# A change to a kernel

A Trainium2 kernel in raw Bass for eight cores. Each change is traced through the code before it is run; then its result is given, and at the end why.

## The inputs

From the reference program:

~~~python
D_MODEL = 2048
BATCH = 4
SEQ = 2048
DEPTH = 1
DEC_BATCH = 128
DEC_SEQ = 4
GLA_HEADS = 4
GLA_DK_TOTAL = D_MODEL // 2
GLA_DV_TOTAL = D_MODEL
GLA_DK = GLA_DK_TOTAL // GLA_HEADS
GLA_DV = GLA_DV_TOTAL // GLA_HEADS
GLA_GATE_RANK = 16
GLA_GATE_TAU = 16.0
GLA_CHUNK = 16
CONV_CHANNELS = D_MODEL
CONV_WIDTH = 31
D_FF = 4 * D_MODEL
NORM_EPS = 1e-6
IN_SPLIT = (GLA_DK_TOTAL, GLA_DK_TOTAL, GLA_DV_TOTAL, GLA_DV_TOTAL, GLA_GATE_RANK,
            CONV_CHANNELS, CONV_CHANNELS, D_MODEL, D_MODEL)
D_IN = sum(IN_SPLIT)
def setup_inputs(seed: int = 0) -> dict:
    key = jax.random.key(seed)
    ks = jax.random.split(key, 24)
    nrm = jax.random.normal
    f32 = jnp.float32
    L = DEPTH
    return {
        "x_prompt": nrm(ks[0], (BATCH, SEQ, D_MODEL), f32),
        "x_sample": nrm(ks[1], (DEC_BATCH, DEC_SEQ, D_MODEL), f32),
        "state_gla": 2.0 * nrm(ks[2], (L, DEC_BATCH, GLA_HEADS, GLA_DK, GLA_DV), f32),
        "state_conv": 0.5 * nrm(ks[3], (L, DEC_BATCH, CONV_WIDTH - 1, CONV_CHANNELS), f32),
        "w_in": nrm(ks[4], (L, D_MODEL, D_IN), f32) * D_MODEL ** -0.5,
        "w_a2": nrm(ks[5], (L, GLA_GATE_RANK, GLA_DK_TOTAL), f32) * GLA_GATE_RANK ** -0.5,
        "b_a": 0.1 * nrm(ks[6], (L, GLA_DK_TOTAL), f32),
        "g_gla_norm": 1.0 + 0.1 * nrm(ks[7], (L, GLA_DV), f32),
        "w_o_gla": nrm(ks[8], (L, GLA_DV_TOTAL, D_MODEL), f32) * GLA_DV_TOTAL ** -0.5,
        "w_dw": nrm(ks[9], (L, CONV_WIDTH, CONV_CHANNELS), f32) * CONV_WIDTH ** -0.5,
        "b_dw": 0.02 * nrm(ks[10], (L, CONV_CHANNELS), f32),
        "g_ln": 1.0 + 0.1 * nrm(ks[11], (L, CONV_CHANNELS), f32),
        "b_ln": 0.02 * nrm(ks[12], (L, CONV_CHANNELS), f32),
        "w_pw2": nrm(ks[13], (L, CONV_CHANNELS, D_MODEL), f32) * CONV_CHANNELS ** -0.5,
        "w_out": nrm(ks[14], (L, D_MODEL, D_MODEL), f32) * D_MODEL ** -0.5,
        "g_norm1": 1.0 + 0.1 * nrm(ks[15], (L, D_MODEL), f32),
        "g_norm2": 1.0 + 0.1 * nrm(ks[16], (L, D_MODEL), f32),
        "w_ff1": nrm(ks[17], (L, D_MODEL, D_FF), f32) * D_MODEL ** -0.5,
        "w_ff2": nrm(ks[18], (L, D_FF, D_MODEL), f32) * D_FF ** -0.5,
        "g_final": 1.0 + 0.1 * nrm(ks[19], (D_MODEL,), f32),
    }
~~~

## The kernel

This version passes the check below. Parts that the changes do not touch are left out, as marked.

~~~python
import contextlib
import numpy as np
import concourse.bass as bass
import concourse.mybir as mybir
from concourse.bass_utils import run_bass_kernel_spmd
F32 = mybir.dt.float32
BF16 = mybir.dt.bfloat16
AF = mybir.ActivationFunctionType
ALU = mybir.AluOpType
D = 2048
DIN = 14352
NT = 1088
# ... lines 13 to 15 left out
    0, 128, 256, 384, 512, 576, 640, 704, 720, 736, 738)
K_ID32 = 866
# ... lines 18 to 23 stand in the diff
    def __init__(self, nc, name, step=1):
        self.sem = nc.alloc_semaphore(name)
        self.step = step
        self.n = 0
        self.value = {}
    def plan(self, key):
        self.n += self.step
        self.value[key] = self.n
    def at(self, key):
        return self.sem, self.value[key]
    def end(self):
        return self.sem, self.n
class Banks:
    def __init__(self):
        self.of = {}
        self.before = {}
        self.now = {}
        self.turn = 0
    def put(self, key, bank, done, out):
        done.plan(key)
        self.of[key] = bank
        self.before[key] = self.now.get(bank)
        self.now[bank] = (out, key)
    def ring(self, key, n, done, out):
        self.put(key, self.turn % n, done, out)
        self.turn += 1
def build_program():
    nc = bass.Bass("TRN2", target_bir_lowering=False)
    def din(name, shape):
        return nc.dram_tensor(name, list(shape), F32, kind="ExternalInput").ap()
    def dout(name, shape):
        return nc.dram_tensor(name, list(shape), F32, kind="ExternalOutput").ap()
    x_main = din("x_main", [1024, D])
    x_pre = din("x_pre", [1024, D])
    x_smp = din("x_smp", [64, D])
# ... lines 59 to 68 left out
    w_out = din("w_out", [D, D])
    g_n1 = din("g_n1", [1, D])
    g_n2 = din("g_n2", [1, D])
    g_fin = din("g_fin", [1, D])
# ... lines 73 to 78 stand in the diff
    sc_p = dout("sc_p", [30, D])
    sg_s = dout("sg_s", [16, 4, 256, 512])
    sc_s = dout("sc_s", [16, 30, D])
    w_in_v = w_in.rearrange("(kc p) n -> p kc n", p=128)
# ... lines 83 to 86 left out
    w_ff2_v = w_ff2.rearrange("(kc p) n -> p kc n", p=128)
    sc_v = sc_in.rearrange("(sq sl) r c -> (sl r) sq c", sl=4)
    AW = 16512
    R1 = AW + 32768
    R2 = R1 + 34816
    R3 = R2 + 34816
    R4 = R3 + 34816
    R5 = R4 + 34816
    AC = R5 + 18432
    size = {F32: 4, BF16: 2}
    def at(name, off, shape, dt):
        return nc.alloc_sbuf_tensor_at(name, [128] + list(shape), dt, offset=off)[:]
    def several(name, off, n, shape, dt):
        step = -(-int(np.prod(shape)) * size[dt] // 32) * 32
        return [at("%s%d" % (name, i), off + i * step, shape, dt) for i in range(n)]
    wslot = several("wslot", AW, 2, (16, 512), BF16)
    cst = at("cst", AC, (CW,), F32)
    ident_b = at("ident_b", AC + 3616, (128,), BF16)
# ... lines 105 to 108 left out
    eps_t = at("eps_t", AC + 10784, (1,), F32)
# ... lines 110 to 117 left out
    bank = [nc.alloc_psum_tensor("bank%d" % i, [128, 512], F32)[:] for i in range(5)]
    bankOS = nc.alloc_psum_tensor("bankOS", [128, 512], F32)[:]
    tbank = [nc.alloc_psum_tensor("tbank%d" % i, [128, 1024], BF16)[:] for i in range(2)]
    pbank = bank + [bankOS] + tbank
# ... lines 122 to 146 left out
    qk, vv = [], []
# ... lines 148 to 185 left out
    mixT = at("mixT", R4, (16, NT), BF16)
# ... lines 187 to 189 left out
    m2_sb = at("m2_sb", R5 + 6144, (512,), F32)
    t1 = several("t1_", R5 + 8192, 2, (512,), F32)
# ... lines 192 to 209 stand in the diff
    pj = Tally(nc, "s_pe_proj")
    pja = Tally(nc, "s_act_read_proj")
# ... lines 212 to 216 left out
    ld_w = [Tally(nc, "s_ld_w%d" % i, 16) for i in range(2)]
    ld_gb = Tally(nc, "s_ld_gain", 16)
    ld_x = [Tally(nc, "s_ld_x%d" % i, 16) for i in range(2)]
    ss_a = Tally(nc, "s_act_stat")
    h_ok = Tally(nc, "s_dve_h")
# ... lines 222 to 248 left out
    ga_ok = Tally(nc, "s_act_gate")
    m1_ok = Tally(nc, "s_dve_m1")
# ... lines 251 to 257 stand in the diff
        loads.append((("wk", h), [(w_in_v[:, :, C_K + h * 256:C_K + (h + 1) * 256], 0, 256)]))
        loads.append((("wv", h), [(w_in_v[:, :, C_V + h * 512:C_V + (h + 1) * 512], 0, 512)]))
    for h in range(4):
        loads.append((("qk", h), [(w_in_v[:, :, C_Q + h * 256:C_Q + (h + 1) * 256], 0, 256),
# ... lines 262 to 273 left out
    for q in range(4):
        loads.append((("out", q), [(w_out_v[:, :, q * 512:(q + 1) * 512], 0, 512)]))
    for g in range(8):
        for half in range(2):
            c0 = g * 1024 + half * 512
# ... lines 279 to 285 stand in the diff
        for _ in parts:
            ld_w[i % 2].plan(key)
# ... lines 288 to 293 stand in the diff
    def put_t(key, out):
        B.put(key, T0 + tn[0] % 2, mm, out)
        tn[0] += 1
        out.plan(key)
    def ring(key, out, n=NB):
        B.ring(key, n, mm, out)
        out.plan(key)
# ... lines 301 to 313 left out
    for tb in range(8):
# ... lines 315 to 318 left out
        for tb in range(8):
# ... lines 320 to 342 left out
        for tb in range(9):
            proj_bank(("qk", h, tb), qk_out(tb))
        for tb in range(9):
# ... lines 346 to 369 left out
        for tb in range(8):
# ... lines 371 to 407 left out
        for kind in ("ga", "wo"):
# ... lines 409 to 441 left out
    for q in range(4):
        for c in range(4):
            for t in range(3):
                ring(("gb", q, c, t), rda)
        for c in range(4):
# ... lines 447 to 466 stand in the diff
    for k in range(6):
        ld_c.plan("all")
# ... lines 469 to 475 stand in the diff
            ld_x[b % 2].plan((k, b))
    def plan_rms(n, k):
        for b in range(n):
            for what in ("sum", "ln", "r"):
                ss_a.plan((k, b, what))
            if k == "y":
                y_ok.plan(b)
            else:
                h_ok.plan((k, b))
# ... lines 485 to 490 left out
        for tb in range(8):
# ... lines 492 to 495 left out
    for h in range(4):
        s_bf.plan((h, 0))
        for tb in (8, 0, 1, 2, 3, 4, 5, 6, 7):
# ... lines 499 to 504 left out
        for tb in range(8):
# ... lines 506 to 512 left out
                s0_bf.plan((h, s))
                s0_st[s % 2].plan((h, s))
# ... lines 515 to 522 stand in the diff
    st_sc.plan("old")
# ... lines 524 to 537 left out
    for t in range(3):
        for cc in range(16):
# ... lines 540 to 550 stand in the diff
            e.wait_ge(*out.at(last))
    def group(e, key, out, pairs):
        n = len(pairs)
        for i, (l, r) in enumerate(pairs):
            ins = e.matmul(out, lhsT=l, rhs=r, start=(i == 0), stop=(i == n - 1))
        ins.then_inc(mm.sem, 1)
        return ins
    def last_group(key):
# ... lines 559 to 566 stand in the diff
            return ("sb_", 2 * i + 1)
        if kind in ("ga", "wo", "gb", "pw"):
# ... lines 569 to 575 stand in the diff
            e.wait_ge(*h_ok.at((k, b)))
            for g in range(4):
                key = (name, b, g)
                free(e, key)
                tb_ = pbank[B.of[key]]
                for j in range(4):
                    ins = e.transpose(out=tb_[:, j * 128:j * 128 + T], in_=hs[b % 2][0:T, (4 * g + j) * 128:(4 * g + j + 1) * 128],
                                      identity=ident_b[0:T, 0:T])
                ins.then_inc(mm.sem, 1)
    def pe_prefix(e):
        e.wait_ge(*ld_c.end())
        e.wait_ge(*ld_walr.end())
        e.wait_ge(*c_ready.end())
# ... lines 589 to 596 left out
        def pproj(h, tb):
            ws, vs = slot(("wk", h)), slot(("wv", h))
# ... lines 599 to 626 left out
        for tb in range(8):
# ... lines 628 to 651 left out
        for i, (c0, n) in enumerate(TG):
# ... lines 653 to 877 left out
    def pe_mix(e):
        for u in mixing:
# ... lines 880 to 889 left out
            elif u[0] == "st":
# ... lines 891 to 895 left out
                for cc in (2 * j, 2 * j + 1):
                    e.matmul(bankOS[:, 0:n], lhsT=onesm_b, rhs=cb[:, cc, c0:c0 + n], start=(cc == 0), stop=(cc == 15))
                    e.wait_ge(*sq_ok.at((t, cc)))
                    ins = e.matmul(bank[4][:, 0:n], lhsT=onesm_b, rhs=sq[cc % 2][:, 0:n], start=(cc == 0), stop=(cc == 15))
                ins.then_inc(mm.sem, 1)
        barrier(e, 5)
        for q in range(4):
            for kind in ("gb", "pw"):
                ws = slot((kind, q))
                e.wait_ge(*ld_w[slot_of[(kind, q)]].at((kind, q)))
                rhs = hT if kind == "gb" else cb
                for c in range(4):
                    for t, (c0, n) in enumerate(TG):
                        key = (kind, q, c, t)
# ... lines 910 to 957 stand in the diff
        e.wait_ge(*ss_a.at((k, b, "ln")))
        e.activation(out=s[0:T, 2:3], in_=s[0:T, 1:2], func=AF.Exp, scale=-0.5).then_inc(ss_a.sem, 1)
    def act_rms(e, k, n, xsrc, junk, ss, dst, name):
        def s1(b):
            if b >= 4:
                e.wait_ge(*h_ok.at((k, b - 4)))
            if k == "f":
                act_rms_stat(e, k, b, x1[b], junk, ss)
            else:
                e.wait_ge(*ld_x[b % 2].at((k, b)))
                act_rms_stat(e, k, b, xsrc[b % 2], junk, ss)
        s1(0)
        s1(1)
        for b in range(n):
            T = rows(b)
            if b + 2 < n:
                s1(b + 2)
            for g in (1, 3):
                key = (name, b, g)
                e.wait_ge(*mm.at(key))
                e.activation(out=dst[:, 4 * g:4 * g + 4, b * 128:b * 128 + T],
                             in_=pbank[B.of[key]][:, 0:512].rearrange("p (a b) -> p a b", a=4)[:, :, 0:T],
                             func=AF.Copy).then_inc(rda.sem, 1)
# ... lines 981 to 1019 left out
        for tb in range(8):
# ... lines 1021 to 1035 left out
        seq = [(h, tb) for h in range(4) for tb in (8, 0, 1, 2, 3, 4, 5, 6, 7)]
# ... lines 1037 to 1111 left out
        for kind in ("qk", "v"):
# ... lines 1113 to 1186 left out
    def act_mix(e):
        for u in mixing:
# ... lines 1189 to 1202 left out
            elif u[0] == "fin":
# ... lines 1204 to 1208 left out
                e.activation(out=mean_sb[:, 0:n], in_=bankOS[:, 0:n], func=AF.Copy).then_inc(ln_m.sem, 1)
                e.wait_ge(*ln_v.at(t))
                e.activation(out=m2_sb[:, 0:n], in_=m2_sb[:, 0:n], func=AF.Ln, bias=eps_t).then_inc(ln_r.sem, 1)
                e.wait_ge(*ln_r.at(("ln", t)))
                if t:
                    e.wait_ge(*t2_ok.at(("ap", t - 1, 15)))
                e.activation(out=rstd_sb[:, 0:n], in_=m2_sb[:, 0:n], func=AF.Exp, scale=-0.5).then_inc(ln_r.sem, 1)
            elif u[0] == "ap":
# ... lines 1217 to 1219 left out
                e.activation(out=cb[:, cc, c0:c0 + n], in_=t2[cc % 2][:, 0:n], func=AF.Silu,
                             scale=vecT[:, 16 + cc:17 + cc], bias=vecT[:, 32 + cc:33 + cc]).then_inc(cb_ok.sem, 1)
        barrier(e, 5)
        for q in range(4):
            for c in range(4):
                for t, (c0, n) in enumerate(TG):
                    key = ("gb", q, c, t)
                    e.wait_ge(*mm.at(key))
# ... lines 1228 to 1253 stand in the diff
            e.wait_ge(*ss_a.at((k, b, "r")))
            if b >= 2:
                e.wait_ge(*mm.at((name, b - 2, 3)))
            x = x1[b] if k == "f" else xsrc[b % 2]
            e.scalar_tensor_tensor(out=hs[b % 2][0:T, :], in0=x[0:T, :], scalar=ss[b % 4][0:T, 2:3], in1=gb[0:T, :],
                                   op0=ALU.mult, op1=ALU.mult).then_inc(h_ok.sem, 1)
        e.wait_ge(*ld_gb.at(k))
        s2(0)
        for b in range(n):
            T = rows(b)
            if b + 1 < n:
                s2(b + 1)
            for g in (0, 2):
                key = (name, b, g)
                e.wait_ge(*mm.at(key))
                e.tensor_copy(out=dst[:, 4 * g:4 * g + 4, b * 128:b * 128 + T],
                              in_=pbank[B.of[key]][:, 0:512].rearrange("p (a b) -> p a b", a=4)[:, :, 0:T]).then_inc(rdd.sem, 1)
    def dve_prefix(e):
        e.wait_ge(*ld_c.end())
        e.memset(eps_t, EPS).then_inc(c_ready.sem, 1)
# ... lines 1274 to 1303 left out
        for tb in range(8):
# ... lines 1305 to 1328 left out
        for i, (c0, n) in enumerate(TG):
# ... lines 1330 to 1449 left out
        for kind in ("qk", "v"):
# ... lines 1451 to 1530 left out
    def dve_mix(e):
        for u in mixing:
# ... lines 1533 to 1549 left out
            elif u[0] == "ap":
# ... lines 1551 to 1559 left out
                e.tensor_tensor(out=t2[cc % 2][:, 0:n], in0=t1[cc % 2][:, 0:n], in1=rstd_sb[:, 0:n], op=ALU.mult).then_inc(t2_ok.sem, 1)
        barrier(e, 5)
        for q in range(4):
            for c in range(4):
                fc = q * 4 + c
                for t, (c0, n) in enumerate(TG):
                    key = ("pw", q, c, t)
                    e.wait_ge(*mm.at(key))
                    e.wait_ge(*rda.at(("gb", q, c, t)))
                    i = (c * 3 + t) % 2
# ... lines 1570 to 1619 stand in the diff
            if i >= 2:
                last = last_group(loads[i - 2][0])
                e.wait_ge(*(pj if last[0] in ("qk", "v", "g") else mm).at(last))
            for src, c0, n in parts:
                dst = slot4(key) if c0 < 0 else wslot[i % 2][:, :, c0:c0 + n]
                e.dma_start(out=dst, in_=src).then_inc(ld_w[i % 2].sem, 16)
# ... lines 1626 to 1630 left out
        for h in range(4):
# ... lines 1632 to 1634 left out
            for s in range(16):
# ... lines 1636 to 1641 left out
                e.tensor_scalar(out=Ktm[s % 2][0:64, :], in0=ktS[0:64, :], scalar1=cst[0:64, K_RM + s:K_RM + s + 1], scalar2=None,
                                op0=ALU.mult).then_inc(ktm_ok.sem, 1)
            if h < 3:
# ... lines 1645 to 1650 stand in the diff
        e.dma_start(out=cst, in_=consts).then_inc(ld_c.sem, 16)
        e.dma_start(out=w_a2b[0:16, :], in_=w_a2).then_inc(ld_c.sem, 16)
        e.dma_start(out=w_a2b[16:17, :], in_=b_a).then_inc(ld_c.sem, 16)
        e.dma_start(out=ggn_b, in_=ggn[0:1, :].broadcast_to([128, 512])).then_inc(ld_c.sem, 16)
        e.dma_start(out=vecT, in_=vec_t).then_inc(ld_c.sem, 16)
        e.dma_start(out=wdwT, in_=wdw_t).then_inc(ld_c.sem, 16)
        e.dma_start(out=p_gb, in_=g_n1[0:1, :].broadcast_to([128, D])).then_inc(ld_gb.sem, 16)
        for b in range(8):
            if b >= 2:
                e.wait_ge(*h_ok.at(("p", b - 2)))
            e.dma_start(out=p_x[b % 2], in_=x_pre[b * 128:(b + 1) * 128, :]).then_inc(ld_x[b % 2].sem, 16)
        barrier(e, 0)
        barrier(e, 1)
        e.dma_start(out=m_gb, in_=g_n1[0:1, :].broadcast_to([128, D])).then_inc(ld_gb.sem, 16)
        for b in range(9):
            T = rows(b)
            if b >= 2:
                e.wait_ge(*h_ok.at(("m", b - 2)))
            src = x_main[b * 128:(b + 1) * 128, :] if b < 8 else x_smp
            e.dma_start(out=m_x[b % 2][0:T, :], in_=src).then_inc(ld_x[b % 2].sem, 16)
# ... lines 1671 to 1711 left out
            e.dma_start(out=sc_s[s, 26:30, :], in_=utm[4 * s:4 * s + 4, :]).then_inc(st_sc.sem, 16)
# ... lines 1713 to 1732 stand in the diff
    with nc.Block() as block:
# ... lines 1734 to 1763 left out
def _consts():
    c = np.zeros((128, CW), np.float32)
    c[:, K_ID:K_ID + 128] = np.eye(128, dtype=np.float32)
    j = np.arange(128)[:, None]
    i = np.arange(128)[None, :]
    c[:, K_TRI:K_TRI + 128] = np.where(j <= i, -1.0 / 16, 0.0)
    c[:, K_TRIU:K_TRIU + 128] = np.where(j > i, -1.0 / 16, 0.0)
    c[:, K_MASK:K_MASK + 128] = np.where(j <= i, 1.0, 0.0)
    js = np.arange(64)[:, None]
    is_ = np.arange(64)[None, :]
    same = (js // 4) == (is_ // 4)
    c[:64, K_TRIS:K_TRIS + 64] = np.where(same & (js <= is_), -1.0 / 16, 0.0)
    c[:64, K_TRIUS:K_TRIUS + 64] = np.where(same & (js > is_), -1.0 / 16, 0.0)
    c[:64, K_MASKS:K_MASKS + 64] = np.where(same & (js <= is_), 1.0, 0.0)
    rm = (np.arange(64)[:, None] // 4) == np.arange(16)[None, :]
    c[:64, K_RM:K_RM + 16] = rm
    c[:64, K_SEL:K_SEL + 16] = rm * (-1.0 / 16)
    c[:, K_LAST:K_LAST + 2] = -1.0 / 16
# ... lines 1782 to 1787 stand in the diff
    global _NC
    f = lambda a: np.ascontiguousarray(np.asarray(a, dtype=np.float32))
# ... lines 1790 to 1796 left out
    wdw_t.reshape(32, D)[0:31] = f(w_dw)[0]
    wdw_t = np.ascontiguousarray(wdw_t.transpose(1, 4, 2, 3, 0)).reshape(128, 16, 4, 8)
    shared = {
# ... lines 1800 to 1806 stand in the diff
    for c in range(8):
        b, half = c // 2, c % 2
# ... lines 1809 to 1825 left out
~~~

## The check

Each version is built for the chip and then run in the instruction-level simulator with its race detector on. The run must end, and the outputs must be finite and agree with the reference within bounds. A version can fail by a data race, a semaphore race, a deadlock, NaN or inf, wrong values, a read of memory that it has not written, or a refusal by the build. The simulator fills memory that was never written with NaN and refuses most reads of bytes that still belong to an earlier tile.

## Change 1, to the kernel above

~~~diff
--- before.py
+++ after.py
@@ -18,6 +18,13 @@
 CW = 898
 TG = ((0, 512), (512, 512), (1024, 64))
 NB = 5
+OUT_TB = (4, 5, 6, 7, 0, 1, 2, 3)
+F_SEQ = (4, 8, 5, 6, 7, 0, 1, 2, 3)
+F1_FIRST = ([(j, t) for t in (1, 0, 2) for j in range(4)] + [(j, t) for j in range(4, 8) for t in (1, 0, 2)])
+F1_REST = [(j, t) for j in range(8) for t in range(3)]
+F1_ALL = [(g, j, t) for g in range(8) for j, t in (F1_REST if g else F1_FIRST)]
+TURN_OUT = {7: (4,), 0: (5,), 1: (8, 6), 2: (7,), 3: (0,)}
+TURN_F1 = {0: 1, 1: 2, 2: 3}
 def rows(tb):
     return 128 if tb < 8 else 64
 class Tally:
@@ -73,6 +80,7 @@
     w_ff1 = din("w_ff1", [D, 4 * D])
     w_ff2 = din("w_ff2", [4 * D, D])
     consts = din("consts", [128, CW])
+    pair_in = din("pair", [128, 128])
     y_main = dout("y_main", [1024, D])
     y_smp = dout("y_smp", [64, D])
     sg_p = dout("sg_p", [4, 256, 512])
@@ -192,18 +200,22 @@
     t2 = several("t2_", R5 + 12288, 2, (512,), F32)
     sgb = at("sgb", R5, (4, NT), BF16)
     m1 = several("m1_", R5 + 8704, 2, (512,), F32)
-    x1 = several("x1_", R1, 4, (D,), F32) + several("x1_2", R2, 4, (D,), F32) + [at("x1_8", R3, (D,), F32)]
+    x1 = several("x1_", R1, 4, (D,), F32) + several("x1_2", R2, 4, (D,), F32)
+    x1p = at("x1p", R3, (1024,), F32)
     hfT = at("hfT", R4, (16, NT), BF16)
-    f_gb = at("f_gb", R3 + 8192, (D,), F32)
+    f_gb = at("f_gb", R3 + 4096, (D,), F32)
+    f_gbp = at("f_gbp", R3 + 12288, (1024,), F32)
     f_h = several("f_h", R3 + 16384, 2, (D,), BF16)
-    f_junk = at("f_junk", R3 + 24576, (D,), BF16)
-    f_ss = several("f_ss", R3 + 28672, 4, (4,), F32)
-    xs = several("xs", R3 + 28800, 2, (512,), F32)
+    f_ss = several("f_ss", R3 + 24576, 4, (4,), F32)
+    xs = several("xs", R3 + 24832, 2, (512,), F32)
     fT = at("fT", R5, (8, NT), BF16)
-    y_gb = at("y_gb", R3 + 8192, (D,), F32)
-    yo = [at("yo0", R3 + 16384, (D,), F32)] + several("yo_", R4, 3, (D,), F32)
-    y_junk = at("y_junk", R3 + 24576, (D,), BF16)
-    y_ss = several("y_ss", R3 + 28672, 4, (4,), F32)
+    whome = at("whome", R3 + 4096, (16, 512), BF16)
+    pair = at("pair_sb", AC + 11040, (128,), F32)
+    y_gb = at("y_gb", AC + 14112, (D,), F32)
+    y_gbp = at("y_gbp", R3 + 28928, (1024,), F32)
+    y_junk = at("y_junk", R4, (D,), BF16)
+    y_ss = several("y_ss", R3 + 33024, 4, (4,), F32)
+    pss = [at("pss%d" % i, R3 + 33152 + 32 * i, (2,), F32) for i in range(2)]
     mm = Tally(nc, "s_pe_group")
     rda = Tally(nc, "s_act_read_bank")
     rdd = Tally(nc, "s_dve_read_bank")
@@ -251,7 +263,10 @@
     mix_ok = Tally(nc, "s_dve_mix")
     ld_x1 = [Tally(nc, "s_ld_x1_%d" % i, 16) for i in range(9)]
     xs_ok = Tally(nc, "s_act_xs")
-    st_y = [Tally(nc, "s_st_y%d" % i, 16) for i in range(4)]
+    st_y = Tally(nc, "s_st_y", 16)
+    pss_z = Tally(nc, "s_dve_pss_zero")
+    ld_pair = Tally(nc, "s_ld_pair", 16)
+    ld_f2z = Tally(nc, "s_ld_w_home", 16)
     y_ok = Tally(nc, "s_dve_y")
     loads = []
     for h in range(4):
@@ -279,7 +294,8 @@
             loads.append((("f1", g, half), [(w_ff1_v[:, :, c0:c0 + 512], 0, 512)]))
         for half in range(2):
             k0 = g * 8 + half * 4
-            loads.append((("f2", g, half), [(w_ff2_v[:, k0:k0 + 4, :], -1, 0)]))
+            if (g, half) != (7, 1):
+                loads.append((("f2", g, half), [(w_ff2_v[:, k0:k0 + 4, :], -1, 0)]))
     slot_of = {}
     for i, (key, parts) in enumerate(loads):
         slot_of[key] = i % 2
@@ -288,6 +304,8 @@
     def slot(key):
         return wslot[slot_of[key]]
     def slot4(key):
+        if key == ("f2", 7, 1):
+            return whome.rearrange("p a b -> p (a b)").rearrange("p (a b) -> p a b", a=4)
         return wslot[slot_of[key]].rearrange("p a b -> p (a b)").rearrange("p (a b) -> p a b", a=4)
     B = Banks()
     tn = [0]
@@ -447,20 +465,41 @@
             for t in range(3):
                 ring(("pw", q, c, t), rdd)
                 m1_ok.plan((q, c, t))
+    def plan_fT(b):
+        if b == 8:
+            put_t(("fT", 8, 0), rda)
+        else:
+            put_t(("fT", b, 0), rdd)
+            put_t(("fT", b, 1), rda)
     for cg in range(4):
-        for tb in range(9):
+        if cg % 2:
+            ring(("outp", cg // 2), rdd)
+        for tb in OUT_TB:
             ring(("out", cg, tb), rdd)
-    for b in range(9):
-        for g in range(4):
-            put_t(("fT", b, g), rdd if g % 2 == 0 else rda)
+            if cg == 3:
+                if tb == 5:
+                    ring(("pair", "f"), rda)
+                for b in TURN_OUT.get(tb, ()):
+                    plan_fT(b)
     for g in range(8):
-        for j in range(8):
-            for t in range(3):
-                ring(("f1", g, j, t), rdd)
-        for half in range(2):
-            for tb in range(9):
-                for cg in range(4):
-                    ring(("f2", g, half, tb, cg), rdd)
+        for n, (j, t) in enumerate(F1_REST if g else F1_FIRST):
+            ring(("f1", g, j, t), rdd)
+            if g == 0 and n in TURN_F1:
+                plan_fT(TURN_F1[n])
+        if g < 7:
+            for half in range(2):
+                for tb in range(8):
+                    for cg in range(4):
+                        ring(("f2", g, half, tb, cg), rdd)
+                for q in range(2):
+                    ring(("f2p", g, half, q), rdd)
+    for q in range(2):
+        ring(("f2p", 7, 1, q), rdd)
+    for tb in range(8):
+        for cg in range(4):
+            ring(("f2", 7, 1, tb, cg), rdd)
+        if tb == 0:
+            ring(("pair", "y"), rda)
     for k in range(10):
         for _ in range(4):
             bar.plan(k)
@@ -469,7 +508,9 @@
     ld_walr.plan("all")
     for _ in range(4):
         c_ready.plan("all")
-    for k in ("p", "m", "f", "y"):
+    for k in ("p", "m"):
+        ld_gb.plan(k)
+    for k in ("f", "f", "f", "y", "y", "y"):
         ld_gb.plan(k)
     for n, k in ((8, "p"), (9, "m")):
         for b in range(n):
@@ -515,8 +556,24 @@
         for what in ("sum", "ln", "r"):
             ss_a.plan(("o", h, 8, what))
         st_sgp.plan(h)
-    plan_rms(9, "f")
-    plan_rms(9, "y")
+    for k, seq in (("f", F_SEQ), ("y", (8, 0, 1, 2, 3, 4, 5, 6, 7))):
+        for b in seq:
+            (y_ok if k == "y" else h_ok).plan(b if k == "y" else (k, b))
+    for b in (8, 4, 80, 5, 6, 7, 0, 1, 2, 3):
+        if b != 80:
+            ss_a.plan(("f", b, "sum"))
+        if b != 8:
+            ss_a.plan(("f", b % 72, "ln"))
+            ss_a.plan(("f", b % 72, "r"))
+    for k in ((8, "sum"), (0, "sum"), (0, "ln"), (0, "r"), (8, "ln"), (8, "r")):
+        ss_a.plan(("y",) + k)
+    for b in range(1, 8):
+        for what in ("sum", "ln", "r"):
+            ss_a.plan(("y", b, what))
+    pss_z.plan(0)
+    pss_z.plan(1)
+    ld_pair.plan(0)
+    ld_f2z.plan(0)
     for i in range(2):
         sct_z.plan(i)
         ub_z.plan(i)
@@ -540,11 +597,12 @@
             sq_ok.plan((t, cc))
     for tb in range(9):
         ld_x1[tb].plan(0)
-        st_y[tb % 4].plan(tb)
-    for g in range(8):
-        for j in range(8):
-            for t in range(3):
-                xs_ok.plan((g, j, t))
+        st_y.plan(tb)
+        if tb == 8:
+            ld_x1[tb].plan(0)
+            st_y.plan(tb)
+    for u in F1_ALL:
+        xs_ok.plan(u)
     def free(e, key):
         if B.before[key] is not None:
             out, last = B.before[key]
@@ -559,8 +617,10 @@
         kind, i = key[0], key[1]
         if kind in ("wk", "wv"):
             return ("p" + kind[1], i, 7)
-        if kind in ("qk", "v", "out"):
+        if kind in ("qk", "v"):
             return (kind, i, 8)
+        if kind == "out":
+            return (kind, i, OUT_TB[-1]) if i % 2 else ("outp", i // 2)
         if kind == "g":
             return (kind, i, 3, 2)
         if kind == "glu":
@@ -569,7 +629,7 @@
             return (kind, i, 3, 2)
         if kind == "f1":
             return (kind, i, key[2] * 4 + 3, 2)
-        return (kind, i, key[2], 8, 3)
+        return ("f2p", i, key[2], 1)
     def pe_transpose_rms(e, k, n, hs, name):
         for b in range(n):
             T = rows(b)
@@ -910,48 +970,106 @@
                         free(e, key)
                         group(e, key, pbank[B.of[key]][:, 0:n],
                               [(ws[:, kc, c * 128:(c + 1) * 128], rhs[:, kc, c0:c0 + n]) for kc in range(16)])
-        barrier(e, 6)
     def pe_mlp(e):
+        def turn(b):
+            e.wait_ge(*h_ok.at(("f", b)))
+            src = f_h[F_SEQ.index(b) % 2]
+            for g in range(1 if b == 8 else 2):
+                key = ("fT", b, g)
+                free(e, key)
+                for j in range(8):
+                    ins = e.transpose(out=pbank[B.of[key]][:, j * 128:(j + 1) * 128],
+                                      in_=src[:, (8 * g + j) * 128:(8 * g + j + 1) * 128], identity=ident_b)
+                ins.then_inc(mm.sem, 1)
+        def pair_sum(k, i):
+            e.wait_ge(*ss_a.at((k, 8, "sum")))
+            key = ("pair", k)
+            free(e, key)
+            group(e, key, pbank[B.of[key]][:, 0:2], [(pair, pss[i])])
+        def side_by_side(key, pairs):
+            free(e, key)
+            bk = pbank[B.of[key]]
+            n = len(pairs)
+            for i, (l, left, right) in enumerate(pairs):
+                e.matmul(bk[0:64, :], lhsT=l, rhs=left, start=(i == 0), stop=(i == n - 1))
+                ins = e.matmul(bk[64:128, :], lhsT=l, rhs=right, start=(i == 0), stop=(i == n - 1))
+            ins.then_inc(mm.sem, 1)
+        e.wait_ge(*m1_ok.end())
+        e.wait_ge(*pss_z.end())
+        e.wait_ge(*ld_pair.end())
         for cg in range(4):
             ws = slot(("out", cg))
             e.wait_ge(*ld_w[slot_of[("out", cg)]].at(("out", cg)))
-            for tb in range(9):
-                T = rows(tb)
+            if cg % 2:
+                w0 = slot(("out", cg - 1))
+                side_by_side(("outp", cg // 2), [(mixT[:, kc, 1024:1088], w0[:, kc, :], ws[:, kc, :]) for kc in range(16)])
+            for tb in OUT_TB:
                 key = ("out", cg, tb)
                 free(e, key)
-                group(e, key, pbank[B.of[key]][0:T, :],
-                      [(mixT[:, kc, tb * 128:tb * 128 + T], ws[:, kc, :]) for kc in range(16)])
-        barrier(e, 7)
-        pe_transpose_rms(e, "f", 9, f_h, "fT")
-        e.wait_ge(*rdd.at(("fT", 8, 2)))
-        e.wait_ge(*rda.at(("fT", 8, 3)))
+                group(e, key, pbank[B.of[key]],
+                      [(mixT[:, kc, tb * 128:(tb + 1) * 128], ws[:, kc, :]) for kc in range(16)])
+                if cg == 3:
+                    if tb == 5:
+                        pair_sum("f", 0)
+                    for b in TURN_OUT.get(tb, ()):
+                        turn(b)
         for g in range(8):
-            for half in range(2):
-                wkey = ("f1", g, half)
+            for n, (j, t) in enumerate(F1_REST if g else F1_FIRST):
+                wkey = ("f1", g, j // 4)
                 ws = slot(wkey)
-                e.wait_ge(*ld_w[slot_of[wkey]].at(wkey))
-                for c in range(4):
-                    for t, (c0, n) in enumerate(TG):
-                        key = ("f1", g, half * 4 + c, t)
-                        free(e, key)
-                        group(e, key, pbank[B.of[key]][:, 0:n],
-                              [(ws[:, kc, c * 128:(c + 1) * 128], hfT[:, kc, c0:c0 + n]) for kc in range(16)])
+                c = j % 4
+                c0, w = TG[t]
+                if n in (0, 12):
+                    e.wait_ge(*ld_w[slot_of[wkey]].at(wkey))
+                if g == 0 and n in (0, 4, 8):
+                    b = {0: 7, 4: 3, 8: 8}[n]
+                    if b < 8:
+                        e.wait_ge(*rdd.at(("fT", b, 0)))
+                        e.wait_ge(*rda.at(("fT", b, 1)))
+                    else:
+                        e.wait_ge(*rda.at(("fT", 8, 0)))
+                key = ("f1", g, j, t)
+                free(e, key)
+                group(e, key, pbank[B.of[key]][:, 0:w],
+                      [(ws[:, kc, c * 128:(c + 1) * 128], hfT[:, kc, c0:c0 + w]) for kc in range(16)])
+                if g == 0 and n in TURN_F1:
+                    turn(TURN_F1[n])
+            if g == 7:
+                break
             for half in range(2):
                 wkey = ("f2", g, half)
                 ws = slot4(wkey)
                 e.wait_ge(*ld_w[slot_of[wkey]].at(wkey))
                 e.wait_ge(*rdd.at(("f1", g, half * 4 + 3, 2)))
-                for tb in range(9):
-                    T = rows(tb)
+                for tb in range(8):
                     for cg in range(4):
                         key = ("f2", g, half, tb, cg)
                         free(e, key)
-                        group(e, key, pbank[B.of[key]][0:T, :],
-                              [(fT[:, half * 4 + c, tb * 128:tb * 128 + T], ws[:, c, cg * 512:(cg + 1) * 512]) for c in range(4)])
-        barrier(e, 8)
-    def act_rms_stat(e, k, b, x, junk, ss, n=D):
+                        group(e, key, pbank[B.of[key]],
+                              [(fT[:, half * 4 + c, tb * 128:(tb + 1) * 128], ws[:, c, cg * 512:(cg + 1) * 512]) for c in range(4)])
+                for q in range(2):
+                    side_by_side(("f2p", g, half, q),
+                                 [(fT[:, half * 4 + c, 1024:1088], ws[:, c, q * 1024:q * 1024 + 512],
+                                   ws[:, c, q * 1024 + 512:(q + 1) * 1024]) for c in range(4)])
+        ws2 = (slot4(("f2", 7, 0)), slot4(("f2", 7, 1)))
+        e.wait_ge(*ld_w[slot_of[("f2", 7, 0)]].at(("f2", 7, 0)))
+        e.wait_ge(*ld_f2z.end())
+        e.wait_ge(*rdd.at(("f1", 7, 7, 2)))
+        for q in range(2):
+            side_by_side(("f2p", 7, 1, q),
+                         [(fT[:, j, 1024:1088], ws2[j // 4][:, j % 4, q * 1024:q * 1024 + 512],
+                           ws2[j // 4][:, j % 4, q * 1024 + 512:(q + 1) * 1024]) for j in range(8)])
+        for tb in range(8):
+            for cg in range(4):
+                key = ("f2", 7, 1, tb, cg)
+                free(e, key)
+                group(e, key, pbank[B.of[key]],
+                      [(fT[:, j, tb * 128:(tb + 1) * 128], ws2[j // 4][:, j % 4, cg * 512:(cg + 1) * 512]) for j in range(8)])
+            if tb == 0:
+                pair_sum("y", 1)
+    def act_rms_stat(e, k, b, x, junk, ss, n=D, slot_no=None):
         T = rows(b)
-        s = ss[b % 4]
+        s = ss[(b if slot_no is None else slot_no) % 4]
         e.activation(out=junk[0:T, :], in_=x[0:T, :], func=AF.Square, accum_out=s[0:T, 0:1]).then_inc(ss_a.sem, 1)
         e.wait_ge(*ss_a.at((k, b, "sum")))
         e.activation(out=s[0:T, 1:2], in_=s[0:T, 0:1], func=AF.Ln, scale=1.0 / n, bias=eps_t[0:T, :]).then_inc(ss_a.sem, 1)
@@ -1228,26 +1346,79 @@
                     if q:
                         e.wait_ge(*m1_ok.at((q - 1, c, t)))
                     e.activation(out=sgb[:, c, c0:c0 + n], in_=pbank[B.of[key]][:, 0:n], func=AF.Sigmoid).then_inc(rda.sem, 1)
-        barrier(e, 6)
     def act_mlp(e):
-        barrier(e, 7)
-        act_rms(e, "f", 9, None, f_junk, f_ss, hfT, "fT")
-        i = 0
-        for g in range(8):
-            for j in range(8):
-                for t, (c0, n) in enumerate(TG):
-                    key = ("f1", g, j, t)
-                    e.wait_ge(*mm.at(key))
-                    if i >= 2:
-                        i2 = i - 2
-                        e.wait_ge(*rdd.at(("f1", i2 // 24, i2 // 3 % 8, i2 % 3)))
-                    e.activation(out=xs[i % 2][:, 0:n], in_=pbank[B.of[key]][:, 0:n], func=AF.Copy).then_inc(xs_ok.sem, 1)
-                    i += 1
-        barrier(e, 8)
-        for b in range(9):
+        def pair_square(k, i, junk):
+            e.activation(out=junk, in_=x1p, func=AF.Square, accum_out=pss[i][:, 0:1]).then_inc(ss_a.sem, 1)
+        def pair_root(k, s):
+            key = ("pair", k)
+            e.wait_ge(*mm.at(key))
+            e.activation(out=s[:, 1:2], in_=pbank[B.of[key]][:, 0:1], func=AF.Ln, scale=1.0 / D, bias=eps_t).then_inc(ss_a.sem, 1)
+            e.wait_ge(*ss_a.at((k, 8, "ln")))
+            e.activation(out=s[:, 2:3], in_=s[:, 1:2], func=AF.Exp, scale=-0.5).then_inc(rda.sem, 1)
+            e.wait_ge(*rda.at(key))
+            e.activation(out=s[:, 3:4], in_=s[:, 2:3], func=AF.Copy).then_inc(ss_a.sem, 1)
+        def stat(b):
+            n = F_SEQ.index(b)
+            e.wait_ge(*rdd.at(("out", 3, b)))
+            if n >= 2:
+                e.wait_ge(*mm.at(("fT", F_SEQ[n - 2], 0 if F_SEQ[n - 2] == 8 else 1)))
+            if n >= 4:
+                e.wait_ge(*h_ok.at(("f", F_SEQ[n - 4])))
+            act_rms_stat(e, "f", b, x1[b], f_h[n % 2], f_ss, slot_no=n)
+        def kept(b):
+            if b == 8:
+                key = ("fT", 8, 0)
+                e.wait_ge(*mm.at(key))
+                src = pbank[B.of[key]].rearrange("p (q j c) -> p q j c", q=2, j=4)
+                dst = hfT.rearrange("p (q h j) c -> p q h j c", q=2, h=2)
+                for q in range(2):
+                    for h in range(2):
+                        ins = e.activation(out=dst[:, q, h, :, 1024:1088], in_=src[:, q, :, h * 64:h * 64 + 64], func=AF.Copy)
+                ins.then_inc(rda.sem, 1)
+                return
+            key = ("fT", b, 1)
+            e.wait_ge(*mm.at(key))
+            e.activation(out=hfT[:, 8:16, b * 128:(b + 1) * 128], in_=pbank[B.of[key]].rearrange("p (a b) -> p a b", a=8),
+                         func=AF.Copy).then_inc(rda.sem, 1)
+        def copied(i):
+            g, j, t = F1_ALL[i]
+            key = ("f1", g, j, t)
+            c0, n = TG[t]
+            e.wait_ge(*mm.at(key))
+            if i >= 2:
+                e.wait_ge(*rdd.at(("f1",) + F1_ALL[i - 2]))
+            e.activation(out=xs[i % 2][:, 0:n], in_=pbank[B.of[key]][:, 0:n], func=AF.Copy).then_inc(xs_ok.sem, 1)
+        e.wait_ge(*rdd.at(("outp", 1)))
+        e.wait_ge(*pss_z.end())
+        pair_square("f", 0, f_h[1][:, 0:1024])
+        stat(4)
+        pair_root("f", f_ss[1])
+        stat(5)
+        stat(6)
+        kept(4)
+        stat(7)
+        kept(5)
+        stat(0)
+        kept(8)
+        kept(6)
+        stat(1)
+        kept(7)
+        stat(2)
+        kept(0)
+        stat(3)
+        for i in range(len(F1_ALL)):
+            copied(i)
+            if i in TURN_F1:
+                kept(TURN_F1[i])
+        e.wait_ge(*rdd.at(("f2p", 7, 1, 1)))
+        pair_square("y", 1, y_junk[:, 0:1024])
+        for b in range(8):
+            e.wait_ge(*rdd.at(("f2", 7, 1, b, 3)))
             if b >= 4:
                 e.wait_ge(*y_ok.at(b - 4))
             act_rms_stat(e, "y", b, x1[b], y_junk, y_ss)
+            if b == 0:
+                pair_root("y", f_ss[0])
     def dve_rms(e, k, n, gb, xsrc, hs, ss, dst, name):
         def s2(b):
             T = rows(b)
@@ -1570,50 +1741,137 @@
                     e.tensor_tensor(out=m1[i][:, 0:n], in0=pbank[B.of[key]][:, 0:n], in1=sgb[:, c, c0:c0 + n], op=ALU.mult).then_inc(rdd.sem, 1)
                     e.wait_ge(*rdd.at(key))
                     e.tensor_tensor(out=mixT[:, fc, c0:c0 + n], in0=m1[i][:, 0:n], in1=mixT[:, fc, c0:c0 + n], op=ALU.add).then_inc(m1_ok.sem, 1)
-        barrier(e, 6)
     def dve_mlp(e):
-        for cg in range(4):
-            for tb in range(9):
-                T = rows(tb)
-                key = ("out", cg, tb)
-                e.wait_ge(*ld_x1[tb].at(0))
-                e.wait_ge(*mm.at(key))
-                e.tensor_tensor(out=x1[tb][0:T, cg * 512:(cg + 1) * 512], in0=pbank[B.of[key]][0:T, :],
-                                in1=x1[tb][0:T, cg * 512:(cg + 1) * 512], op=ALU.add).then_inc(rdd.sem, 1)
-        barrier(e, 7)
-        dve_rms(e, "f", 9, f_gb, None, f_h, f_ss, hfT, "fT")
+        def add(tb, cg):
+            key = ("out", cg, tb)
+            if cg == 0:
+                e.wait_ge(*ld_x1[tb].end())
+            e.wait_ge(*mm.at(key))
+            e.tensor_tensor(out=x1[tb][:, cg * 512:(cg + 1) * 512], in0=pbank[B.of[key]],
+                            in1=x1[tb][:, cg * 512:(cg + 1) * 512], op=ALU.add).then_inc(rdd.sem, 1)
+        def add_pair(q):
+            key = ("outp", q)
+            e.wait_ge(*ld_x1[8].end())
+            e.wait_ge(*mm.at(key))
+            e.tensor_tensor(out=x1p[:, q * 512:(q + 1) * 512], in0=pbank[B.of[key]],
+                            in1=x1p[:, q * 512:(q + 1) * 512], op=ALU.add).then_inc(rdd.sem, 1)
+        def scaled(b):
+            n = F_SEQ.index(b)
+            e.wait_ge(*ss_a.at(("f", b, "r")))
+            if n >= 2:
+                e.wait_ge(*mm.at(("fT", F_SEQ[n - 2], 0 if F_SEQ[n - 2] == 8 else 1)))
+            if b == 8:
+                e.scalar_tensor_tensor(out=f_h[n % 2][:, 0:1024], in0=x1p, scalar=f_ss[1][:, 3:4], in1=f_gbp,
+                                       op0=ALU.mult, op1=ALU.mult).then_inc(h_ok.sem, 1)
+            else:
+                e.scalar_tensor_tensor(out=f_h[n % 2], in0=x1[b], scalar=f_ss[n % 4][:, 2:3], in1=f_gb,
+                                       op0=ALU.mult, op1=ALU.mult).then_inc(h_ok.sem, 1)
+        def kept(b):
+            key = ("fT", b, 0)
+            e.wait_ge(*mm.at(key))
+            e.tensor_copy(out=hfT[:, 0:8, b * 128:(b + 1) * 128],
+                          in_=pbank[B.of[key]].rearrange("p (a b) -> p a b", a=8)).then_inc(rdd.sem, 1)
+        def relu2(i):
+            g, j, t = F1_ALL[i]
+            c0, n = TG[t]
+            key = ("f1", g, j, t)
+            e.wait_ge(*xs_ok.at((g, j, t)))
+            if g:
+                e.wait_ge(*mm.at(("f2p", g - 1, j // 4, 1)))
+            e.scalar_tensor_tensor(out=fT[:, j, c0:c0 + n], in0=pbank[B.of[key]][:, 0:n], scalar=0.0, in1=xs[i % 2][:, 0:n],
+                                   op0=ALU.max, op1=ALU.mult).then_inc(rdd.sem, 1)
+        def add2(g, half, tb, cg):
+            key = ("f2", g, half, tb, cg)
+            e.wait_ge(*mm.at(key))
+            if g == 7:
+                e.wait_ge(*rdd.at(("f2", 6, 1, tb, cg)))
+            elif half:
+                e.wait_ge(*rdd.at(("f2", g, 0, tb, cg)))
+            elif g:
+                e.wait_ge(*rdd.at(("f2", g - 1, 1, tb, cg)))
+            e.tensor_tensor(out=x1[tb][:, cg * 512:(cg + 1) * 512], in0=pbank[B.of[key]],
+                            in1=x1[tb][:, cg * 512:(cg + 1) * 512], op=ALU.add).then_inc(rdd.sem, 1)
+        def add2_pair(g, half, q):
+            key = ("f2p", g, half, q)
+            e.wait_ge(*mm.at(key))
+            if g == 7:
+                e.wait_ge(*rdd.at(("f2p", 6, 1, q)))
+            elif half:
+                e.wait_ge(*rdd.at(("f2p", g, 0, q)))
+            elif g:
+                e.wait_ge(*rdd.at(("f2p", g - 1, 1, q)))
+            e.tensor_tensor(out=x1p[:, q * 512:(q + 1) * 512], in0=pbank[B.of[key]],
+                            in1=x1p[:, q * 512:(q + 1) * 512], op=ALU.add).then_inc(rdd.sem, 1)
+        def final(b):
+            e.wait_ge(*ss_a.at(("y", b, "r")))
+            if b == 8:
+                e.scalar_tensor_tensor(out=x1p, in0=x1p, scalar=f_ss[0][:, 3:4], in1=y_gbp,
+                                       op0=ALU.mult, op1=ALU.mult).then_inc(y_ok.sem, 1)
+            else:
+                e.scalar_tensor_tensor(out=x1[b], in0=x1[b], scalar=y_ss[b % 4][:, 2:3], in1=y_gb,
+                                       op0=ALU.mult, op1=ALU.mult).then_inc(y_ok.sem, 1)
+        for cg in range(3):
+            if cg == 1:
+                add_pair(0)
+            for tb in OUT_TB:
+                add(tb, cg)
+        e.wait_ge(*m1_ok.end())
+        for i in range(2):
+            e.memset(pss[i], 0.0).then_inc(pss_z.sem, 1)
+        add_pair(1)
+        add(4, 3)
+        add(5, 3)
+        e.wait_ge(*ld_gb.at("f"))
+        scaled(4)
+        add(6, 3)
+        scaled(8)
+        add(7, 3)
+        scaled(5)
+        kept(4)
+        add(0, 3)
+        scaled(6)
+        kept(5)
+        add(1, 3)
+        scaled(7)
+        kept(6)
+        add(2, 3)
+        scaled(0)
+        kept(7)
+        add(3, 3)
+        scaled(1)
+        kept(0)
+        scaled(2)
         i = 0
         for g in range(8):
-            for j in range(8):
-                for t, (c0, n) in enumerate(TG):
-                    key = ("f1", g, j, t)
-                    e.wait_ge(*xs_ok.at((g, j, t)))
-                    if g:
-                        e.wait_ge(*mm.at(("f2", g - 1, j // 4, 8, 3)))
-                    e.scalar_tensor_tensor(out=fT[:, j, c0:c0 + n], in0=pbank[B.of[key]][:, 0:n], scalar=0.0, in1=xs[i % 2][:, 0:n],
-                                           op0=ALU.max, op1=ALU.mult).then_inc(rdd.sem, 1)
-                    i += 1
+            for n in range(24):
+                relu2(i)
+                if i in TURN_F1:
+                    kept(TURN_F1[i])
+                    if i == 0:
+                        scaled(3)
+                i += 1
+            if g == 7:
+                break
             for half in range(2):
-                for tb in range(9):
-                    T = rows(tb)
+                for tb in range(8):
                     for cg in range(4):
-                        key = ("f2", g, half, tb, cg)
-                        e.wait_ge(*mm.at(key))
-                        if half:
-                            e.wait_ge(*rdd.at(("f2", g, 0, tb, cg)))
-                        elif g:
-                            e.wait_ge(*rdd.at(("f2", g - 1, 1, tb, cg)))
-                        e.tensor_tensor(out=x1[tb][0:T, cg * 512:(cg + 1) * 512], in0=pbank[B.of[key]][0:T, :],
-                                        in1=x1[tb][0:T, cg * 512:(cg + 1) * 512], op=ALU.add).then_inc(rdd.sem, 1)
-        barrier(e, 8)
+                        add2(g, half, tb, cg)
+                for q in range(2):
+                    add2_pair(g, half, q)
+        for q in range(2):
+            add2_pair(7, 1, q)
         e.wait_ge(*ld_gb.at("y"))
-        for b in range(9):
-            T = rows(b)
-            e.wait_ge(*ss_a.at(("y", b, "r")))
-            if b >= 4:
-                e.wait_ge(*st_y[b % 4].at(b - 4))
-            e.scalar_tensor_tensor(out=yo[b % 4][0:T, :], in0=x1[b][0:T, :], scalar=y_ss[b % 4][0:T, 2:3], in1=y_gb[0:T, :],
-                                   op0=ALU.mult, op1=ALU.mult).then_inc(y_ok.sem, 1)
+        for tb in range(8):
+            add2(7, 1, tb, 0)
+            add2(7, 1, tb, 1)
+            if tb == 1:
+                final(8)
+                final(0)
+            elif tb > 1:
+                final(tb - 1)
+            add2(7, 1, tb, 2)
+            add2(7, 1, tb, 3)
+        final(7)
     def pool_program(e):
         def load(i):
             key, parts = loads[i]
@@ -1645,6 +1903,10 @@
                 load(i)
                 i += 1
         while i < len(loads):
+            if loads[i][0] == ("f1", 1, 0):
+                e.wait_ge(*mm.at(("fT", 3, 1)))
+                e.wait_ge(*h_ok.at(("f", 3)))
+                e.dma_start(out=slot4(("f2", 7, 1)), in_=w_ff2_v[:, 60:64, :]).then_inc(ld_f2z.sem, 16)
             load(i)
             i += 1
     def sp_program(e):
@@ -1713,20 +1975,33 @@
         e.wait_ge(*st_sc.end())
         barrier(e, 4)
         barrier(e, 5)
-        barrier(e, 6)
-        for tb in range(9):
-            src = x_main[tb * 128:(tb + 1) * 128, :] if tb < 8 else x_smp
-            e.dma_start(out=x1[tb][0:rows(tb), :], in_=src).then_inc(ld_x1[tb].sem, 16)
-        e.dma_start(out=f_gb, in_=g_n2[0:1, :].broadcast_to([128, D])).then_inc(ld_gb.sem, 16)
-        barrier(e, 7)
-        barrier(e, 8)
-        e.dma_start(out=y_gb, in_=g_fin[0:1, :].broadcast_to([128, D])).then_inc(ld_gb.sem, 16)
-        for b in range(9):
+        def rows_in(tb):
+            e.dma_start(out=x1[tb], in_=x_main[tb * 128:(tb + 1) * 128, :]).then_inc(ld_x1[tb].sem, 16)
+        def halves(ap, t):
+            v = ap.rearrange("t (q h c) -> t q h c", q=2, h=2)
+            return [(t[64 * h:64 * h + 64, :].rearrange("p (q c) -> p q c", q=2), v[:, :, h, :]) for h in range(2)]
+        def gains(src, whole, paired, sem):
+            e.dma_start(out=whole, in_=src[0:1, :].broadcast_to([128, D])).then_inc(sem, 16)
+            for dst, part in halves(src, paired):
+                e.dma_start(out=dst, in_=part.broadcast_to([64, 2, 512])).then_inc(sem, 16)
+        for tb in (4, 5, 6, 7):
+            rows_in(tb)
+        e.dma_start(out=pair, in_=pair_in).then_inc(ld_pair.sem, 16)
+        e.wait_ge(*mm.at(("gb", 3, 3, 2)))
+        for tb in (0, 1, 2, 3):
+            rows_in(tb)
+        e.wait_ge(*mm.at(("pw", 3, 3, 2)))
+        for dst, part in halves(x_smp, x1p):
+            e.dma_start(out=dst, in_=part).then_inc(ld_x1[8].sem, 16)
+        gains(g_n2, f_gb, f_gbp, ld_gb.sem)
+        gains(g_fin, y_gb, y_gbp, ld_gb.sem)
+        e.wait_ge(*y_ok.at(8))
+        for dst, part in halves(y_smp, x1p):
+            e.dma_start(out=part, in_=dst).then_inc(st_y.sem, 16)
+        for b in range(8):
             e.wait_ge(*y_ok.at(b))
-            dst = y_main[b * 128:(b + 1) * 128, :] if b < 8 else y_smp
-            e.dma_start(out=dst, in_=yo[b % 4][0:rows(b), :]).then_inc(st_y[b % 4].sem, 16)
-        for i in range(4):
-            e.wait_ge(*st_y[i].end())
+            e.dma_start(out=y_main[b * 128:(b + 1) * 128, :], in_=x1[b]).then_inc(st_y.sem, 16)
+        e.wait_ge(*st_y.end())
     def barrier(e, k):
         e.drain().then_inc(bar.sem, 1)
         e.wait_ge(*bar.at(k))
@@ -1782,6 +2057,9 @@
     c[:, K_ONESM:K_ONESM + 128] = 1.0 / 2048
     c[:, K_ID32:K_ID32 + 32] = np.tile(np.eye(32, dtype=np.float32), (4, 1))
     return c
+def _pair():
+    p = np.arange(128)
+    return (p[:, None] % 64 == p[None, :] % 64).astype(np.float32)
 _NC = None
 def kernel(x_prompt, x_sample, state_gla, state_conv, w_in, w_a2, b_a, g_gla_norm, w_o_gla,
            w_dw, b_dw, g_ln, b_ln, w_pw2, w_out, g_norm1, g_norm2, w_ff1, w_ff2, g_final):
@@ -1800,7 +2078,7 @@
         "w_in": f(w_in)[0], "w_a2": f(w_a2)[0], "b_a": f(b_a)[0].reshape(1, 1024), "ggn": f(g_gla_norm)[0].reshape(1, 512),
         "w_o_gla": f(w_o_gla)[0], "wdw_t": wdw_t, "vec_t": vec_t,
         "w_pw2": f(w_pw2)[0], "w_out": f(w_out)[0], "g_n1": f(g_norm1)[0].reshape(1, D), "g_n2": f(g_norm2)[0].reshape(1, D),
-        "g_fin": f(g_final).reshape(1, D), "w_ff1": f(w_ff1)[0], "w_ff2": f(w_ff2)[0], "consts": _consts(),
+        "g_fin": f(g_final).reshape(1, D), "w_ff1": f(w_ff1)[0], "w_ff2": f(w_ff2)[0], "consts": _consts(), "pair": _pair(),
     }
     in_maps = []
     zeros = np.zeros((1024, D), np.float32)
~~~

### Trace

1. Hunks in order.
 - Constants: new orders `OUT_TB`, `F_SEQ`, `F1_FIRST`, `TURN_OUT`, `TURN_F1`.
 - Input `pair` [128,128].
 - SBUF map: `x1p` at R3, `f_gb`, `f_gbp`, `f_h`, `xs`, `whome`, `pair`, `y_gb`, `y_gbp`, `y_junk`, `y_ss`, `pss`.
 - Semaphores: one `st_y`, new `pss_z`, `ld_pair`, `ld_f2z`.
 - Loads: ("f2",7,1) leaves the slot ring and goes to `whome`.
 - Plans: banks for out, outp, pair, fT, f1, f2, f2p; ss_a, h_ok, y_ok.
 - PE, ACT, DVE: barriers 6, 7 and 8 removed, phases interleaved.
 - Pool: one extra DMA. SP: loads without barriers, stores from x1.
 - Host: `_pair`.

2. Space inside R3 (34816 bytes). x1p 0..4096; f_gb 4096..12288; f_gbp 12288..16384; f_h 16384..24576; f_ss 24576..24704 (four of 32); xs 24832..28928; y_gbp 28928..33024; y_ss 33024..33152; pss 33152..33216. No overlap. whome is 16·512·2 = 16384, at 4096..20480: it covers f_gb, f_gbp and f_h[0]. y_junk at R4 covers hfT's first 4096 bytes. x1_0..3 take 32768 of R1, x1_4..7 the same of R2.

3. pair at AC+11040 takes 512 bytes to 11552; y_gb at AC+14112 runs to AC+22304. AC = 16512+32768+4·34816+18432 = 206976, so y_gb ends at 229280. 224 KiB is 229376, so 96 bytes remain. Whether the 16 KiB descriptor scratch lies in there depends on the builder; AW = 16512 = 16384+128 suggests it sits at the bottom. Who else lives at AC+11040 and AC+14112 is in omitted lines.

4. Bank ring. NB = 5 and T0 is omitted; pbank has bank0..4, OS, then the two tbanks at 6 and 7. fT uses [128,1024] BF16 tbanks: 8 transposes of 128 columns fill one exactly. Each element output is bf16, in is f_h bf16. kept(8): bank viewed q=2, j=4, c=128; for the half h, columns h·64..+64 go to hfT chunk (q h j), 1024:1088. x1p's partition 64h+r, column q·512+c holds model column q·1024+h·512+c, so chunk 8q+4h+j. The layout agrees. put_t plan ("fT",8,0) rda, one increment per kept: `ins.then_inc` only on the last of four, which ACT finishes in order.

5. PSUM layout of side_by_side: left writes partitions 0:64, right 64:128 of one bank. Quadrants 0–1 and 2–3 are separate zero regions, so two open groups with start flags do not clear each other. lhsT has K=128, M=64: column tiles 0 and 64. For outp q=0: w0 = cg0 columns 0..511 in partitions 0..63, ws = cg1 columns 512.. in 64..127, x1p columns 0..512. That is q=0, h=0 and h=1. Agrees. f2p: q·1024 and +512. Agrees.

6. Weight release. Loads i-2: last_group("out",0) is ("outp",0), issued in cg=1 before cg1's rows. Slot 0 is free then. ("out",1): ("out",1,3), last OUT_TB, right. For f1: ("f1",g,key[2]*4+3,2); with F1_FIRST first half ends at t=2, j=3 (n=11), second half j=7 order (1,0,2), ends t=2. Right. f2: ("f2p",g,half,1). ("f2",7,0) has i-2 = ("f1",7,0); nothing waits on the f2 7 keys after. Indices: after removal all parity stays as before. ("f2",7,0) is in `ld_w` planned normally; ("f2",7,1) in slot4 special-cased. Good.

7. Does any removed key survive? `rdd.at(("f2",6,1,tb,cg))` exists. DVE g==7 uses ("f2",7,1,..) planned. `last_group` is called only for loads[i-2]. `xs_ok` planned by F1_ALL. bar.plan(range(10)): barriers 6, 7, 8 are planned but no longer waited on. If barrier(e,9) exists at the end it would wait for 40 with only 28 given; in the old printed text the highest barrier is 8, and block lines are omitted. The end of sp_program shows no barrier 9; the earlier mention stays unseen, except that old kernel planned 10 and visibly used none above 8.

8. Plan order against issue order, rdd (DVE). Plan: out cg0 8; cg1: outp0, 8; cg2 8; cg3: outp1, out 4, out 5, pair f (rda), out 6, out 7 then fT4, out 0 then fT5, out 1 then fT8, fT6, out 2 then fT7, out 3 then fT0, then f1 n=0, fT1 and so on. DVE issue: add_pair(1), add 4, 5, 6, 7, kept 4, add 0, kept 5, add 1, kept 6, add 2, kept 7, add 3, kept 0, relu2(0), kept 1. Matches. In cg1 add_pair(0) precedes the adds. Matches.

9. rda (ACT). Plan: pair f, fT4, 5, 8, 6, 7, 0, 1, 2, 3, pair y. ACT: pair_root's Exp increments rda, then kept 4, 5, 8, 6, 7, 0, then 1, 2, 3 after copied 0, 1, 2. Matches. f1 banks are freed by rdd.

10. mm order on PE: out 5 then pair_sum, then out 6, out 7 + turn 4, out 0 + turn 5, out 1 + turns 8, 6, out 2 + 7, out 3 + 0, f1 n0 + turn 1. Same as the plan. Tail: f2p q0,q1, then tb rows, pair y after tb 0. Matches.

11. ss_a plan: f: 8 sum; 4 sum, ln, r; 80: 80 % 72 = 8 ln, r; then 5, 6, 7, 0, 1, 2, 3. b=8 sum only. ACT: pair_square, stat 4, pair_root (Ln, and Copy as "r"). Matches. y: (8,sum), (0,sum), (0,ln), (0,r), (8,ln), (8,r), then 1..7. ACT: pair_square y, b=0 stat, pair_root. Matches. h_ok by F_SEQ: DVE scaled 4, 8, 5, 6, 7, 0, 1, 2, 3. Matches. y_ok: 8, 0, 1..7; final(8), final(0), final(1) at tb 2, ..., final(6) at 7, then final(7). Matches.

12. Does the stage chain deadlock? DVE scaled(8) after add 6 needs ACT pair_root, needing mm pair f, which PE issues after out 5, before out 6. ACT stat(4) needs add 4 only. pair_sum needs ss_a sum 8, after add_pair(1). Fine. scaled(6), n=3, needs mm fT8, issued by PE after out 1. DVE issues scaled(6) after add(0,3), before add(1,3). PE: out 1 needs a ring bank freed: rings are five deep, the earlier users are out 0, 7, 6, pair, 5; fine. turn(8) needs h_ok 8, done. fT8 bank: fT4 uses two keys, g=0 and g=1, so tn runs 4:(0,1), 5:(0,1), 8:(0), 6:(1,0). fT8 goes in the bank of fT5 g0, freed by DVE kept(5). DVE kept(5) is issued after scaled(6), and scaled(6) waits for mm of fT8. The suspicion gets its own step.

13. With real numbers. `F_SEQ = (4, 8, 5, 6, ...)` gives `F_SEQ.index(6)` = 3, so `scaled(6)` executes `e.wait_ge(*mm.at(("fT", F_SEQ[n - 2], 0 if F_SEQ[n - 2] == 8 else 1)))` with F_SEQ[1] = 8: it needs mm of ("fT",8,0).
 `put_t` alternates `T0 + tn[0] % 2`. Call fT4's banks a, b; fT5 then has g0 in a, g1 in b; fT8 has a. `B.before[("fT",8,0)]` is therefore (rdd, ("fT",5,0)), whatever the starting parity. The ring keys use only `turn % 5`, banks 0 to 4, so they do not come between if T0 names the tbanks, as the 1024-column views require.
 PE `turn(8)` runs `free(e, key)`, which does `e.wait_ge(*out.at(last))`: rdd at DVE's `kept(5)`.
 DVE's text is `add(0, 3)`, `scaled(6)`, `kept(5)`. The increment PE wants follows the instruction that wants PE.

14. Can rdd reach that value otherwise? The plan places fT5's rdd value directly after ("out",3,0). DVE stopped at `scaled(6)` has given every increment through `add(0, 3)` and none more, so rdd is exactly one short. Only DVE raises rdd here. Can mm reach fT8's value otherwise? PE is in order; at `turn(8)` it has given out 1 and nothing later. One short as well.

15. Earlier stops? `scaled(5)`, n=2, needs fT4 g1; PE issues turn 4 after out 7, with older bank users long read. `turn(5)` g0 needs `kept(4)`, which follows `scaled(5)` and needs only fT4. That one closes. `scaled(8)`, n=1, has no mm wait. So execution does reach step 13's pair.

16. Remaining places. ACT `stat(6)` (n=3) also needs fT8's mm and writes f_h[1]; it comes before `kept(4)`, whose rda value frees bank b for fT5 g1. PE stops still earlier, at `turn(5)` g1: it waits for rda of ("fT",4,1), which ACT gives after `stat(6)`, and `stat(6)` waits for mm of fT8, after turn 5. A second cycle of the same kind, met slightly before the first. It corrects step 13's account of where PE first halts: `turn(5)` completes only g0, so fT8 is never attempted.
 whome overwrites f_gb, f_gbp and f_h[0] after h_ok 3 and mm of fT3 g1; all their readers are past. y_junk in R4 comes after `rdd.at(("f2p",7,1,1))`, past all f1 reads.

17. Weighing. Numbers agree between plans and issue orders, the layouts fit, and operands look legal. The interleaving does not: ACT `stat(6)` sits before `kept(4)` and DVE `scaled(6)` before `kept(5)`, while two transpose banks must be emptied by those very reads before fT8 can be issued. Both cycles hold on every schedule, since all waits are on in-order engines and counted semaphores. Omitted lines in the earlier sections and the residents of AC+11040 to AC+22304 cannot be judged. The forecast is a hang in the out-projection's last quarter, around the transposes of block 5 and the paired sample block.

Verdict before the run: it deadlocks (chance of passing: 4 in 100).

### Result

The version deadlocked.

~~~text
DeadlockException: Deadlock detected!
simulate(): machine quiescent with 5 timeline(s) still parked — deadlock:
  Core 0: PE waits for DVE, DVE waits for PE.
  Core 0: PE is stuck at I-13427 (EventSemaphore, just after kernel.py:613): s_dve_pss_zero (Sem162) is 0 and must be >= 2. DVE I-23580 (Memset, kernel.py:1820) would add 1, but comes 59 instructions after I-23521, where DVE is stuck; 1 more instruction would add to it.
  Core 0: DVE is stuck at I-23521 (EventSemaphore, just before kernel.py:1750): s_pe_group (Sem100) is 1197 and must be >= 1198. PE I-13446 (Matmult, kernel.py:613) would add 1, but comes 19 instructions after I-13427, where PE is stuck; 754 more instructions would add to it.
  Core 0: SP is stuck at I-29915 (EventSemaphore, just before kernel.py:2000): s_dve_y (Sem165) is 0 and must be >= 1. DVE I-25615 (TensorScalarPtr, kernel.py:1808) would add 1, but comes 2094 instructions after I-23521, where DVE is stuck; 8 more instructions would add to it.
  Core 0: ACT is stuck at I-28212 (EventSemaphore, just before kernel.py:1351): s_dve_read_bank (Sem102) is 595 and must be >= 621. DVE I-23522 (TensorTensor, kernel.py:1750) would add 1, but comes 1 instruction after I-23521, where DVE is stuck; 743 more instructions would add to it.
  Core 0: PL is stuck at I-29171 (EventSemaphore, just before kernel.py:1883): s_pe_group (Sem100) is 1197 and must be >= 1206. PE I-13446 (Matmult, kernel.py:613) would add 1, but comes 19 instructions after I-13427, where PE is stuck; 754 more instructions would add to it.
~~~

## Trying a fix

PE needs s_dve_pss_zero at 2, but has 0, at the head of `pe_mlp`. DVE is stuck 59 instructions before the memset, needing s_pe_group 1198, one above 1197; PE's first out group comes 19 instructions after its stop. The new `e.wait_ge(*pss_z.end())` closes this cycle, since the memsets follow three rounds of `add`. Only `pair_sum` reads `pss`, so the wait belongs there. Behind it lie the cycles of steps 13 and 16, and `stat(0)` before `kept(8)`, whose read frees the bank of fT6 g1. Each read must precede the waiting step. Also, the y gains raise `ld_gb` unordered against the wait for "f"; SP must wait between. Two Square writes share `y_junk` with no wait between; `f_h[1]` is free then.

~~~diff
--- before.py
+++ after.py
@@ -983,4 +983,5 @@
                 ins.then_inc(mm.sem, 1)
         def pair_sum(k, i):
+            e.wait_ge(*pss_z.end())
             e.wait_ge(*ss_a.at((k, 8, "sum")))
             key = ("pair", k)
@@ -996,5 +997,4 @@
             ins.then_inc(mm.sem, 1)
         e.wait_ge(*m1_ok.end())
-        e.wait_ge(*pss_z.end())
         e.wait_ge(*ld_pair.end())
         for cg in range(4):
@@ -1395,10 +1395,10 @@
         pair_root("f", f_ss[1])
         stat(5)
+        kept(4)
         stat(6)
-        kept(4)
+        kept(5)
         stat(7)
-        kept(5)
+        kept(8)
         stat(0)
-        kept(8)
         kept(6)
         stat(1)
@@ -1412,5 +1412,5 @@
                 kept(TURN_F1[i])
         e.wait_ge(*rdd.at(("f2p", 7, 1, 1)))
-        pair_square("y", 1, y_junk[:, 0:1024])
+        pair_square("y", 1, f_h[1][:, 0:1024])
         for b in range(8):
             e.wait_ge(*rdd.at(("f2", 7, 1, b, 3)))
@@ -1830,6 +1830,6 @@
         kept(4)
         add(0, 3)
+        kept(5)
         scaled(6)
-        kept(5)
         add(1, 3)
         scaled(7)
@@ -1995,4 +1995,5 @@
             e.dma_start(out=dst, in_=part).then_inc(ld_x1[8].sem, 16)
         gains(g_n2, f_gb, f_gbp, ld_gb.sem)
+        e.wait_ge(*ld_gb.at("f"))
         gains(g_fin, y_gb, y_gbp, ld_gb.sem)
         e.wait_ge(*y_ok.at(8))
~~~

PE can issue the out groups before the memsets, and on each engine the read of a transpose bank now stands before that engine's wait for the turn that reuses it. The orders of rda, rdd, ss_a and h_ok stay as planned, because only steps on different tallies change places. The new SP wait depends on its own three DMAs alone. What remains is the space around AC+14112, whose earlier users stand in left-out lines, and a race that the deadlock hid. Chance of passing: 72 in 100.

The patched version passed the check.

The pass confirms that the six hunks together let the run end without a reported race; the patched version was not run on a chip. They cure the wait cycles and keep the interleaving. SP now issues the y gains only after the f gains land, which gives up that overlap. PE's moved wait adds little order, since ACT already waits for `pss_z.end()` before its first `pair_square`. No run tested the `ld_gb` wait or the `f_h[1]` hunk alone.

## Why change 1 failed

An in-order engine cannot pass a wait, so the instruction that raises a count must not stand, on its own engine, behind something that needs the waiting engine's later work. Before the change, barriers 6, 7 and 8 parted these phases, and no `pss` wait existed.

For `ld_gb` the rule is that an increment which a wait did not count is safe only when it is ordered after the wait, or after the increments that the wait counted. DMAs spread over several engines give no such order by themselves. Barriers 7 and 8 used to part the two gain loads.

The Trainium skill's page "Debugging Trainium Hangs" lists unsatisfiable semaphore waits as a cause, so a chip should hang too (inferred, not run).

The trace in hindsight. The forecast of a deadlock came true by a wrong cause. Steps 12 to 16 decided it. No step asks who raises `pss_z` before PE waits for it, though the lines are printed.

Step 15, "So execution does reach step 13's pair", is false: DVE stops at its first `add(4, 0)`. Step 17, "a hang in the out-projection's last quarter", is false: it is before the first `out` group. Step 16, "PE stops still earlier, at `turn(5)` g1", is false for the same reason: PE stops at `pss_z.end()`, ahead of every turn.

The two cycles, `stat(6)` before `kept(4)` and `scaled(6)` before `kept(5)`, recount as real but lie behind the first, so no run met them. The patched version reverses both pairs, and also `stat(0)` and `kept(8)`, a cycle that no step names.

No step weighs the y gains' increments against the wait for "f". Steps 3 and 7 rested partly on left-out lines; the pass shows that neither doubt stopped the patched version.

To carry over. When barriers give way to semaphore waits, find for each new wait the instruction that raises it, and check that nothing ahead of that instruction on its own engine needs, directly or through another engine, what the waiting engine does later. Start with the first waits met, before the fine interleaving.
